# A change to a kernel

A Trainium2 kernel in raw Bass. Each change is traced through the code before it is run; then its result is given, and at the end why.

## The inputs

From the reference program:

~~~python
D_MODEL = 1024
BATCH = 1
SEQ = 256
DEPTH = 1
DEC_BATCH = 8
DEC_SEQ = 1
PAST_LEN = 256
PAGE_SIZE = 128
HEAD_DIM = 64
N_HEADS = D_MODEL // HEAD_DIM
ATTN_WIDTH = N_HEADS * HEAD_DIM
ROT_DIM = HEAD_DIM // 4
ROPE_THETA = 500000.0
MOBA_BLOCK = 256
MOBA_TOPK = 3
Q_CHUNK = 64
SSM_HEAD_DIM = 64
SSM_WIDTH = D_MODEL
SSM_HEADS = SSM_WIDTH // SSM_HEAD_DIM
SSM_GROUPS = 2
D_STATE = 128
CONV_W = 4
SSD_CHUNK = 128
CONV_DIM = SSM_WIDTH + 2 * SSM_GROUPS * D_STATE
MIX_WIDTH = ATTN_WIDTH + SSM_WIDTH
IN_COLS = 3 * ATTN_WIDTH + SSM_WIDTH + CONV_DIM + SSM_HEADS
PEER_HEADS = 8
PEER_NKEYS = 128
PEER_EXPERTS = PEER_NKEYS * PEER_NKEYS
PEER_QDIM = 256
PEER_TOPK = 16
PEER_CHUNK = 256
EPS = 1e-6
NEG_INF = -1e30
kernel_name = 'hybrid_moba_ssd_peer_step'
~~~

The reference program's inputs, by name, type and shape:

~~~text
x_prompt: float32 [1, 256, 1024]
x_sample: float32 [8, 1, 1024]
cache_k: float32 [1, 20, 128, 16, 64]
cache_v: float32 [1, 20, 128, 16, 64]
page_table: int32 [8, 2]
state_conv: float32 [1, 8, 3, 1536]
state_ssm: float32 [1, 8, 16, 64, 128]
g_mix: float32 [1, 1024]
w_in: float32 [1, 1024, 5648]
conv_w: float32 [1, 4, 1536]
conv_b: float32 [1, 1536]
dt_bias: float32 [1, 16]
a_log: float32 [1, 16]
d_skip: float32 [1, 16]
g_attn: float32 [1, 1024]
g_ssd: float32 [1, 1024]
w_out: float32 [1, 2048, 1024]
g_ffn: float32 [1, 1024]
peer_wq: float32 [1, 1024, 2048]
peer_keys: float32 [1, 8, 2, 128, 128]
peer_u: float32 [1, 16384, 1024]
peer_v: float32 [1, 16384, 1024]
g_final: float32 [1024]
~~~

## The kernel

This version passes the check below. Parts that the changes do not touch are left out, as marked.

~~~python
import math
from contextlib import ExitStack
import numpy as np
import concourse.bass as bass
from concourse import mybir
ALU = mybir.AluOpType
ACT = mybir.ActivationFunctionType
F32 = mybir.dt.float32
F32R = mybir.dt.float32r
BF16 = mybir.dt.bfloat16
U32 = mybir.dt.uint32
I32 = mybir.dt.int32
AX_X = mybir.AxisListType.X
P = 128
D = 1024
KD = D // P
TP = 256
NB = 8
NT = TP + NB
# ... lines 20 to 22 left out
NH = 16
# ... lines 24 to 27 left out
GROUPS = 2
# ... lines 29 to 31 left out
Q0, K0, V0 = (Z0 + KD * n for n in (1, 2, 3))
B0, C0 = X0 + KD, X0 + KD + GROUPS
PROJ = 4 * KD + CONV_CH
MIXC = 2 * KD
PH = 8
# ... lines 37 to 39 left out
HS, NS = 4, 6
SIDE, SPAN = 4, 32
NQ = NB // SIDE
SLOTS, KU, VU = 3, KD, 2 * NPG * NQ
WIN = 2 * NH - 2
N_IN, N_OUT, N_Q = PROJ, KD * MIXC // KD, 2 * PH
# ... lines 46 to 50 left out
PIECE = 4 * P
RAW = 8
HL = 4
# ... lines 54 to 69 left out
(P_GMIX, P_CW, P_CB, P_DSK, P_GAT, P_GSSD, P_GFFN, P_GFIN, P_DTB, P_ALOG) = np.cumsum(
    [0, KD, CONV_CH * CONV_W, CONV_CH, KD, KD, KD, KD, KD, 1]).tolist()
P_ALL = P_ALOG + 1
def constants():
# ... lines 74 to 94 left out
    sel = np.zeros((NH, KD, P), np.float32)
# ... lines 96 to 99 left out
def build(nc, t):
    ctx = ExitStack()
    with ctx:
        def sb(name, shape, dt=F32, where=ctx):
            return where.enter_context(nc.sbuf_tensor(name, shape, dt))
        def ps(name, where, shape=(P, 512)):
            return where.enter_context(nc.psum_tensor(name, list(shape), F32))
# ... lines 107 to 122 left out
        par = sb("par", [P, P_ALL])
# ... lines 124 to 134 left out
            def link(*ins):
                for x in ins:
                    x.then_inc(s, 1)
                n[0] += len(ins)
                eng.wait_ge(s, n[0])
# ... lines 140 to 142 left out
            def link(*ins):
                for x in ins:
                    x.then_inc(s, 1)
                n[0] += len(ins)
                eng.wait_ge(s, base + n[0])
# ... lines 148 to 156 left out
        mix = sb("mix", [P, MIXC, NT], where=st)
        with ExitStack() as early:
            proj = sb("proj", [P, PROJ, NT], where=early)
# ... lines 160 to 184 left out
        wo = sb("wo", [P, HL, 2, PIECE], F32R, where=st)
# ... lines 186 to 193 left out
        o6 = sb("o6", [P, KD, NB], where=st)
        ptab = sb("ptab", [1, NB * NPG], I32, where=st)
        def part(flat, at, *shape):
            n = math.prod(shape)
            names = "abcde"[:len(shape)]
            flat = flat[:, at:at + n]
            if len(shape) == 1:
                return flat
            return flat.rearrange(f"p ({' '.join(names)}) -> p {' '.join(names)}", **dict(zip(names[1:], shape[1:])))
        wide = bcb[:].rearrange("p a g b n -> p (a g b n)")
        sq, sel = part(wide, 0, KD, NT), part(wide[0:NH], KD * NT, KD, P)
# ... lines 205 to 207 left out
        val_slots = part(room, 0, SLOTS, SIDE, D // 2)
        spot = 0
        brow = part(room[0:NB], NS * D - 2 * GROUPS * P, 2 * GROUPS, P)
        cv = part(room, spot, 2, TP)
        old_s = part(room, spot + 2 * TP, CONV_CH, NB, CONV_W - 1)
        spot += 2 * TP + CONV_CH * NB * (CONV_W - 1)
        conv_s = part(room, spot, CONV_CH, NB, CONV_W)
        cs4 = part(room, spot + CONV_CH * NB * CONV_W, CONV_CH, NB, CONV_W)
        cvs = part(room, spot + 2 * CONV_CH * NB * CONV_W, CONV_CH, NB)
        dtw = part(att[0:NH], 0, 6, NT)
        tmp = part(att, 0, 2, NT)
        vtok = part(att, 2 * NT, TT, P)
        sc = part(att, 2 * NT + TP, 2, 3 * P)
        pt = part(att, 2 * NT + TP + 6 * P, 2, 3 * P)
        rr = part(att, 2 * NT + TP, 4, NT)
        cb, btok = part(ssd, 0, TT, GROUPS, P), part(ssd, 4 * P, TT, GROUPS, P)
        dec, wgt, xtok = part(ssd, 8 * P, 2, TP), part(ssd, 12 * P, 2, TP), part(ssd, 16 * P, TT, P)
        eb, cs, xw = part(ssd, 18 * P, 2, P), part(ssd, 20 * P, 2, P), part(ssd, 22 * P, TT, P)
        flat5, flatp, flath = (x[:].rearrange(f"p {n} -> p ({n})") for x, n in ((u5, "b n"), (up, "b n"), (hs, "s b n")))
        sel6 = part(wide, KD * NT, KD, P)
        q6w = part(rstd[:].rearrange("p a n -> p (a n)"), 0, 2, NB, WIN)
        pt6, p6 = part(flath, 0, NQ, NPG, P), part(flath, NQ * NPG * P, NQ, PAST)
        v6 = part(flath, NB * P, NQ, D)
        val_homes = [val_slots[:, s] for s in range(SLOTS)] + [part(flath, NB * P, SIDE, D // 2)]
        val_homes.append(part(xn[:].rearrange("p k n -> p (k n)"), 0, SIDE, D // 2))
        V_HOME = (2, 3, 4, 0, 1, 2, 4, 0)
        sq0 = part(flatp, 0, 3, NT)
        sq1 = part(ssd, 24 * P - 4 * NT, 4, NT)
        tmp6, fe6 = part(flath, 3 * NB * P, KD, NB), part(flath, 3 * NB * P + KD * NB, KD, 2, NB)
        def mix_half(x, k):
            if x == 0:
                return mixr[:, k]
            return mixs[:, k - KD // 2] if KD // 2 <= k < KD else mixr[:, MIXC + k if k < KD else MIXC + k - KD // 2]
        pj = [ps(f"pj{i}", st) for i in range(2)]
        hd = [ps(f"hd{i}", st) for i in range(2)]
        swb, bcp, xbp, yb = ps("swb", st), ps("bcp", st), ps("xbp", st), ps("yb", st)
        o6_bank = [(bcp, xbp), (swb, yb)]
        out_bank = [pj[0], pj[1], bcp, xbp, swb, yb, hd[1], hd[0]]
# ... lines 246 to 263 left out
        hs_full = [sem(f"hs_full{s}") for s in range(HS)]
        hs_out = [sem(f"hs_out{s}") for s in range(HS)]
        decayed, fed, st_done, ys_done = map(sem, ("decayed", "fed", "st_done", "ys_done"))
# ... lines 267 to 274 left out
        (unit_used, picked, zeroed, q_spread, qk6_ready, own_ready, own_copied, max6, exp6, sel6_in, pt6_ready, pts_ready, cleared6, diffs6, rates6, fe_ready, spread6,
         v6_ready, v6_masked, att_s) = map(sem, (
             "unit_used", "picked", "zeroed", "q_spread", "qk6_ready", "own_ready", "own_copied", "max6", "exp6", "sel6_in",
             "pt6_ready", "pts_ready", "cleared6", "diffs6", "rates6", "fe_ready", "spread6", "v6_ready", "v6_masked", "att_s"))
        sq_c, pre_p, pre_l, pre1, xg_done, early_out = map(sem, ("sq_c", "pre_p", "pre_l", "pre1", "xg_done", "early_out"))
        sums_read, o_hi, o_lo, o_used, mix_hi, mix_lo = map(sem, (
            "sums_read", "out_hi", "out_lo", "out_used", "mix_hi", "mix_lo"))
# ... lines 282 to 286 left out
        c_own = sem("c_own")
        HALF = NB // 4
        CT = [CONV_CH - 4 + n for n in range(4)] + list(range(KD))
        def mixer_sync(sp):
# ... lines 291 to 296 left out
            def out_tile(i):
                sp.wait_ge(o_lo, 2 * (i - N_IN - RING) + 2)
                sp.dma_start(ring[:, i % RING], t["w_ring"][i].rearrange("p (a b) -> p a b", a=KD)).then_inc(ring_full[i % RING], 16)
            def state(c):
                s = c % HS
                if c >= HS:
                    sp.wait_ge(hs_out[s], 16 * (c // HS))
                    sp.wait_ge(ys_done, c - HS + 1)
                sp.dma_start(hs[:, s], t["state_ssm"][:, c]).then_inc(hs_full[s], 16)
            def state_out(c):
                sp.wait_ge(st_done, c + 1)
                sp.dma_start(t["ssm_s"][:, c], hs[:, c % HS]).then_inc(hs_out[c % HS], 16)
            def page_of(b, g):
                return sp.value_load(ptab[0:1, b * NPG + g:b * NPG + g + 1], min_val=0, max_val=t["n_pool"] - 1)
            def keys(u, samples=range(SIDE)):
                cc, q, s = u // NQ, u % NQ, u % SLOTS
                if u >= SLOTS:
                    sp.wait_ge(unit_used, u - SLOTS + 1)
                for j in samples:
                    for g in range(NPG):
                        at = page_of(q * SIDE + j, g)
# ... lines 318 to 320 left out
            def values(n):
                q, m, g = n // (2 * NPG), n // NPG % 2, n % NPG
                if n == 1:
                    sp.wait_ge(ys_done, KD - 1)
                    for s in (1, 2):
                        sp.wait_ge(hs_out[s], 16 * (KD // HS))
# ... lines 327 to 330 left out
                for j in range(SIDE):
                    at = page_of(q * SIDE + j, g)
# ... lines 333 to 335 left out
            for i in range(CONV_CH):
                tile(i)
                if i == 3:
                    sp.dma_start(ptab[:], t["page_table"]).then_inc(ptab_in, 16)
                    sp.dma_start(sel, t["sel"]).then_inc(sel_in, 16)
                if 4 <= i < 4 + HS:
                    state(i - 4)
            sp.wait_ge(acs_kept, 16)
            def decay_rows(c):
# ... lines 345 to 347 left out
                sp.dma_start(bcx[:].rearrange("p j n -> p (j n)"), t["acs_rows"].rearrange("(c j) n -> c (j n)", j=2)[c:c + 1].broadcast_to([P, 2 * TP])
                             ).then_inc(bcx_in, 16)
            decay_rows(0)
            for c in range(KD):
                for n in range(4):
# ... lines 353 to 357 left out
                    if n == 3 and 2 <= c < KD - HS + 2:
                        state(c - 2 + HS)
# ... lines 360 to 372 left out
                        keys(7)
                        values(1)
                if c == 1:
                    sp.wait_ge(convs_done, 2)
                    store(sp, t["conv_s"], tail_s[:])
                    store(sp, t["conv_p"], tail_p[:])
            tile(N_IN)
            values(2)
            tile(N_IN + 1)
            values(4)
# ... lines 383 to 395 stand in the diff
            store(sp, t["v_out"], proj[:, V0:V0 + KD])
            sp.wait_ge(h1_done, KD)
            store(sp, t["ssm_p"], h1[:])
            sp.sem_inc(early_over, 1)
            for i in range(N_IN + RING + 2, N_IN + N_OUT + RING):
                out_tile(i)
            for s in range(HS):
                sp.wait_ge(hs_out[s], 16 * (KD // HS))
            sp.wait_ge(out_done, 16 * outs[0])
            mixer_outs.append(outs[0])
            sp.wait_ge(mixed_l, 1)
            sp.wait_ge(reopened, 1)
        def mixer_gpsimd(pool):
# ... lines 409 to 413 left out
            for c in range(KD):
                s, g = c % HS, c * GROUPS // KD
                pool.wait_ge(bc_in, 16)
                pool.wait_ge(st_done, c)
                for h in range(HALF, NB + HALF, HALF):
                    b = slice(h - HALF, h)
                    fed_in = nc.gpsimd.tensor_tensor(up[:, b], bcb[:, 0, g, b], xdt[:, c, b].unsqueeze(2).broadcast_to([P, HALF, P]),
# ... lines 421 to 424 left out
                for h in range(HALF, NB + HALF, HALF):
                    b = slice(h - HALF, h)
                    sums = nc.gpsimd.tensor_tensor(hs[:, s, b], hs[:, s, b], up[:, b], ALU.add)
                sums.then_inc(st_done, 1)
            def values(n):
                q, m, g = n // (2 * NPG), n // NPG % 2, n % NPG
                pool.wait_ge(unit_used, {0: KU - 2, 3: KU - 1}[n])
                for j in range(SIDE):
                    b = q * SIDE + j
# ... lines 434 to 438 left out
            pool.wait_ge(ptab_in, 16)
            for c in range(KD - 1):
                if c == KD - 2:
                    values(0)
                pool.wait_ge(o_copied, 2 * c + 2)
                to = sq_att[:, c and 1 + c % 2, 0:TP]
                nc.gpsimd.tensor_tensor(to, mix[:, c, 0:TP], mix[:, c, 0:TP], ALU.mult).then_inc(sq_c, 1)
                if c:
                    pool.wait_ge(sq_c, c + 1)
                    if c >= 2:
# ... lines 449 to 454 stand in the diff
                    pool.sem_clear(passing_nums)
                    pool.sem_inc(reopened, 1)
                pool.wait_ge(o_hi, n + 1)
                nc.gpsimd.tensor_tensor(wo[:, n % HL, 1], raw_o[:, n % RAW], wo[:, n % HL, 0].bitcast(F32), ALU.subtract
                                        ).then_inc(o_lo, 1)
        def mixer_tensor(pe):
            opened(pe, *ring_used)
            def tile(i):
                s = i % RING
                pe.wait_ge(ring_full[s], 16 * (i // RING) + 16)
# ... lines 465 to 480 left out
            nc.tensor.matmul(hd[0][:, 0:NT], ones, sq[:, 0], start=True, stop=True).then_inc(summed, 1)
            pe.wait_ge(wdt_in, 16)
            for k in range(KD):
                mm = nc.tensor.matmul(hd[1][0:NH, 0:NT], wdt[:, k], xg[:, k], start=(k == 0), stop=(k == KD - 1))
            mm.then_inc(dt_ready, 1)
            def scores(c):
# ... lines 487 to 492 left out
                for j in range(2):
                    nc.tensor.transpose(hd[j][:, 3 * P:4 * P], proj[:, V0 + c, j * P:(j + 1) * P], ident)
                for q0, q1, k1, at in ((0, P, P, 0), (P, TP, TP, P)):
                    for j in range(2):
                        r = slice(j * HD, (j + 1) * HD)
                        mm = nc.tensor.matmul(hd[j][:, at:at + k1], proj[r, Q0 + c, q0:q1], proj[r, K0 + c, 0:k1], start=True, stop=True)
                        if q0:
                            mm.then_inc(s_ready, 1)
            def turn_probs(c):
                for j in range(2):
                    pe.wait_ge(p_ready, 2 * c + j + 1)
                    for n in range(3):
                        mm = nc.tensor.transpose(hd[j][:, n * P:(n + 1) * P], sc[:, j, n * P:(n + 1) * P], ident)
                    mm.then_inc(p_turned, 1)
            def attend(c):
                for n, (k, at) in enumerate(((0, 0), (0, P), (1, P))):
                    for j in range(2):
                        r = slice(j * HD, (j + 1) * HD)
                        if n == 0:
                            pe.wait_ge(pt_copied, 2 * c + j + 1)
                        mm = nc.tensor.matmul(hd[j][r, at:at + P], vtok[:, k, r], pt[:, j, n * P:(n + 1) * P],
# ... lines 514 to 516 left out
            def expand(c):
# ... lines 518 to 522 left out
                for k in range(TT):
                    mm = nc.tensor.transpose(xbp[:, k * P:(k + 1) * P], proj[:, X0 + c, k * P:(k + 1) * P], ident)
                mm.then_inc(x_turned, 1)
            def ends(c):
                g = c * GROUPS // KD
# ... lines 528 to 531 left out
            def mixed(c):
# ... lines 533 to 538 left out
                for n, k in enumerate((0, 1, 1)):
                    for j in range(2):
                        r, at = slice(j * HD, (j + 1) * HD), j * TP + k * P
# ... lines 542 to 544 left out
            for i in range(1, CONV_CH):
                tile(i)
                if i == 6:
                    pe.wait_ge(acs_ready, 1)
                    for k in range(TT):
                        for j, src in enumerate((acs, dth, dtw[:, 4])):
                            at = (k * 3 + j) * NH
                            mm = nc.tensor.transpose(yb[:, at:at + NH], src[:, k * P:(k + 1) * P], cst[0:NH, C_ID:C_ID + NH])
# ... lines 553 to 555 left out
                    for c in range(KD):
                        mm = nc.tensor.matmul(swb[:, c * 2 * NB:(c + 1) * 2 * NB], sel[:, c], dd[:].rearrange("h a b -> h (a b)"),
                                              start=True, stop=True)
                    mm.then_inc(dd_done, 1)
                if i == 7:
                    pe.wait_ge(silu_done, 4)
                    for k in range(TT):
                        for g in range(GROUPS):
                            tk = slice(k * P, (k + 1) * P)
                            at = (k * GROUPS + g) * P
                            nc.tensor.matmul(bcp[:, at:at + P], proj[:, B0 + g, tk], proj[:, C0 + g, tk], start=True, stop=True)
                            mm = nc.tensor.transpose(xbp[:, at:at + P], proj[:, B0 + g, tk], ident)
# ... lines 568 to 570 left out
                    for n, at in enumerate((B0, B0 + 1, C0, C0 + 1)):
                        mm = nc.tensor.transpose(hd[0][0:NB, n * P:(n + 1) * P], proj[:, at, TP:NT], ident)
                    mm.then_inc(bc_ready, 1)
            def key_unit(u):
                cc, q, s = u // NQ, u % NQ, u % SLOTS
# ... lines 576 to 578 left out
                pe.wait_ge(key_full[s], 16 * SIDE * NPG * (u // SLOTS + 1))
                for x in range(2):
                    c = 2 * cc + x
                    for j in range(SIDE):
                        mm = nc.tensor.matmul(part((swb, bcp)[q][j * SPAN:j * SPAN + NH], 0, NPG, P),
                                              q6w[:, x, q * SIDE + j, NH - 2 - 2 * c:2 * NH - 2 - 2 * c],
# ... lines 585 to 605 left out
            def turn_sample_probs():
                pe.wait_ge(exp6, NQ)
                pe.wait_ge(pj_copied, N_IN - 1)
                for q in range(NQ):
# ... lines 610 to 612 left out
            def value_unit(n):
# ... lines 614 to 616 left out
                pe.wait_ge(val_full[n], 16 * SIDE)
                for j in range(SIDE):
                    mm = nc.tensor.matmul(o6_bank[q][m][j * SPAN:j * SPAN + NH], pt6[:, q, g, j * SPAN:j * SPAN + NH],
# ... lines 620 to 624 left out
            for c in range(KD):
                for j in range(SIDE):
                    mm = nc.tensor.matmul(pj[1][j * SPAN:j * SPAN + NH, OWN:OWN + NQ], pick[:, c], qk6[:, c, j::SIDE],
                                          start=(c == 0), stop=(c == KD - 1))
            mm.then_inc(own_ready, 1)
            def group_sums(n):
                pe.wait_ge(sq_s, n + 1)
                for k in range(4):
                    of = sq1[:, k] if n else sq0[:, k] if k < 3 else mix[:, KD - 1]
                    mm = nc.tensor.matmul(sum_bank[n][:, 0:NT], ones, of, start=(k == 0), stop=(k == 3))
                mm.then_inc(sum_s, 1)
            pe.wait_ge(y_done, KD)
            group_sums(0)
            turn_sample_probs()
            pe.wait_ge(own_copied, 1)
            group_sums(1)
            pe.wait_ge(h1_done, KD)
            value_unit(0)
# ... lines 643 to 664 stand in the diff
                    if half:
                        pe.wait_ge(mix_lo, a + 1)
                    pe.wait_ge(o_hi, n + 1)
                    for kind, (m, x) in enumerate(((0, 0), (0, 1), (1, 0))):
                        if m == 1:
                            pe.wait_ge(o_lo, n + 1)
                        for k in range(4):
                            mm = nc.tensor.matmul(out_bank[d][:, 0:NT], wo[:, n % HL, m, k * P:(k + 1) * P],
                                                  mix_half(x, half * KD + 4 * a + k),
                                                  start=(start and a + kind + k == 0), stop=(stop and a + kind + k == 6))
                    mm.then_inc(o_used, 1)
            def values(q):
                pe.wait_ge(v6_masked, 2 * q + 2)
                for c in range(KD):
                    at = c * NB + q * SIDE
                    mm = nc.tensor.matmul(hd[1][:, at:at + SIDE], v6[:, q, c * P:(c + 1) * P], row_of, start=True, stop=True)
                mm.then_inc(v6_ready, 1)
            def spread_rates():
                pe.wait_ge(fe_ready, 2 * NQ)
                pe.wait_ge(sel6_in, 16 * SIDE)
                for c in range(KD):
                    at = KD * NB + c * 2 * NB
                    mm = nc.tensor.matmul(hd[1][:, at:at + 2 * NB], sel6[:, c], fe[:].rearrange("p a b -> p (a b)"), start=True, stop=True)
                mm.then_inc(spread6, 1)
            def late_sums():
                pe.wait_ge(var_p, 1)
                pe.wait_ge(pre_l, 1)
                nc.tensor.matmul(hd[0][:, 0:NB], ones, rr[:, 3, 0:NB], start=True, stop=True).then_inc(sum_l, 1)
# ... lines 693 to 700 stand in the diff
            attend(KD - 1)
            pe.wait_ge(v6_masked, 2)
            out_half(N_IN + 2, 2, 1, True, False)
            pe.wait_ge(o_copied, 2 * KD)
            pe.wait_ge(pre_p, KD - 2)
# ... lines 706 to 711 stand in the diff
            values(0)
# ... lines 713 to 721 stand in the diff
            for d in range(6):
                out_half(N_IN + 7 + d, d, 0, False, True)
            out_half(N_IN + 13, 6, 0, False, True)
            pe.wait_ge(var_l, 1)
            out_half(N_IN + 14, 7, 1, True, False)
            out_half(N_IN + 15, 7, 0, False, True)
        def mixer_scalar(act):
            act.dma_start(par[:], t["par"]).then_inc(par_in, 16)
            act.dma_start(cst[:], t["cst"][:, 0:C_LAST]).then_inc(cst_in, 16)
            act.dma_start(wdt[:], t["w_dt"]).then_inc(wdt_in, 16)
# ... lines 732 to 738 left out
            def copy(i):
                at = CT[i] if i < CONV_CH else (Q0, K0, V0, Z0)[(i - CONV_CH) % 4] + (i - CONV_CH) // 4
                act.wait_ge(ring_used[i % RING], i // RING + 2)
                nc.scalar.copy(proj[:, at, :], pj[i % 2][:, 0:NT]).then_inc(pj_copied, 1)
            def silu(i):
                act.wait_ge(conv_done, i + 1)
                nc.scalar.activation(proj[:, CT[i], 0:TP], cv[:, i % 2], ACT.Silu, bias=par[:, P_CB + CT[i]:P_CB + CT[i] + 1]
                                     ).then_inc(silu_done, 1)
            def silu_samples(n):
                act.wait_ge(convs_done, n + 1)
                a, b = ((KD, CONV_CH), (0, KD))[n]
                nc.scalar.activation(proj[:, a:b, TP:NT], cvs[:, a:b], ACT.Silu).then_inc(silus_done, 1)
# ... lines 751 to 765 left out
            def probs_out(c):
                for j in range(2):
                    act.wait_ge(p_turned, 2 * c + j + 1)
                    nc.scalar.copy(pt[:, j], hd[j][:, 0:3 * P]).then_inc(pt_copied, 1)
            def attended(c):
                for j in range(2):
                    r = slice(j * HD, (j + 1) * HD)
                    act.wait_ge(o_ready, 2 * c + j + 1)
                    nc.scalar.copy(mix[r, c, 0:TP], hd[j][r, 0:TP]).then_inc(o_copied, 1)
# ... lines 775 to 780 left out
            nc.scalar.activation(par[0:NH, P_ALOG:P_ALOG + 1], par[0:NH, P_ALOG:P_ALOG + 1], ACT.Exp).then_inc(dt_b, 1)
# ... lines 782 to 798 left out
            for i in range(6, CONV_CH):
                if i == 8:
# ... lines 801 to 803 left out
                    nc.scalar.copy(brow.rearrange("b a n -> b (a n)"), hd[0][0:NB]).then_inc(bc_copied, 1)
                    act.wait_ge(bc_copied, 1)
                    act.dma_start(t["bc_rows"].rearrange("a b n -> b a n"), brow).then_inc(bc_kept, 16)
                if i == 10:
                    act.wait_ge(bc_kept, 16)
                    act.wait_ge(dd_done, 1)
                    act.dma_start(wide, t["bc_rows"].rearrange("(o a) b n -> o (a b n)", o=1).broadcast_to([P, 2 * GROUPS * NB * P])
# ... lines 811 to 815 left out
            def decay_state(c):
                s = c % HS
                act.wait_ge(hs_full[s], 16 * (c // HS) + 16)
# ... lines 819 to 828 left out
            def spread(c):
# ... lines 830 to 832 left out
                if c >= 2:
                    act.wait_ge(unit_used, NQ * (c // 2))
                for j in range(2):
                    r = slice(j * HD, (j + 1) * HD)
                    nc.scalar.copy(q6w[r, c % 2, :, NH - 2 + j], proj[r, Q0 + c, TP:NT]).then_inc(q_spread, 1)
            def gates(n):
                act.wait_ge(pj_copied, CONV_CH + 16 * n + 16)
                k = slice(Z0 + 4 * n, Z0 + 4 * n + 4)
                nc.scalar.activation(proj[:, k], proj[:, k], ACT.Silu).then_inc(z_done, 1)
            def squares(n):
                act.wait_ge(gated, n + 1)
                if n == 0:
                    act.wait_ge(st_done, KD)
                    nc.scalar.activation(sq0, mix[:, KD:KD + 3], ACT.Square)
                    nc.scalar.activation(mix[:, KD - 1], mix[:, KD + 3], ACT.Square).then_inc(sq_s, 1)
                else:
                    nc.scalar.activation(sq1, mix[:, KD + 4:MIXC], ACT.Square).then_inc(sq_s, 1)
# ... lines 850 to 871 left out
            def sample_exps(b):
                act.wait_ge(hs_out[0], 16 * (KD // HS))
# ... lines 874 to 876 left out
            def out_high(first, end):
                for n in range(first, end):
                    s = n // 2 % RING
                    act.wait_ge(ring_full[s], 16 * ((N_IN + n // 2) // RING) + 16)
                    if n >= HL:
                        act.wait_ge(o_used, n - HL + 1)
                    nc.scalar.copy(wo[:, n % HL, 0], raw_o[:, n % RAW]).then_inc(o_hi, 1)
            gates(1)
            squares(0)
            for b in range(NQ):
# ... lines 887 to 891 left out
            act.wait_ge(hs_out[0], 16 * (KD // HS))
            nc.scalar.copy(pt6.rearrange("p q g n -> p (q g n)"), pj[0][:, 0:NQ * PAST]).then_inc(pts_ready, 1)
            for n in range(GROUPS):
                act.wait_ge(var_s, n + 1)
                nc.scalar.activation(tmp[:, n], tmp[:, n], ACT.Sqrt).then_inc(root_s, 1)
                if n == 0:
                    act.wait_ge(sum_s, 2)
                    out_high(0, 2)
            for n in range(2):
                act.wait_ge(mixed_s, 4 * n + 4)
                nc.scalar.copy(mixr[:, KD + 4 * n:KD + 4 * n + 4], mix[:, KD + 4 * n:KD + 4 * n + 4]).then_inc(mix_hi, 1)
            out_high(2, 4)
            act.sem_inc(early_over, 1)
            exps(KD - 1)
            out_high(4, 6)
# ... lines 907 to 909 left out
            act.wait_ge(o_copied, 2 * KD)
            act.wait_ge(ys_done, KD)
            nc.scalar.activation(sq_att[:, KD - 1, 0:TP], mix[:, KD - 1, 0:TP], ACT.Square).then_inc(sq_p, 1)
            out_high(6, 8)
            act.wait_ge(var_p, 1)
            nc.scalar.activation(rr[:, 0, 0:TP], rr[:, 0, 0:TP], ACT.Sqrt).then_inc(root_p, 1)
            out_high(8, 10)
            for n in range(2):
                act.wait_ge(mixed_p, 4 * n + 4)
                nc.scalar.copy(mixr[:, 4 * n:4 * n + 4, 0:TP], mix[:, 4 * n:4 * n + 4, 0:TP]).then_inc(mix_hi, 1)
# ... lines 920 to 932 stand in the diff
            def mark(ins):
                ins.then_inc(own, 1)
                count[0] += 1
                return count[0]
            def link(*ins):
                for x in ins:
                    n = mark(x)
                dve.wait_ge(own, n)
            link(nc.vector.memset(pick[:], 0.0))
            for j in range(2):
                nc.vector.memset(pick[j * HD:(j + 1) * HD].rearrange("p c h -> p (c h)")[:, j::NH + 2], 1.0).then_inc(picked, 1)
            dve.wait_ge(par_in, 16)
            for n in range(4):
                dve.wait_ge(x_in[n], 16)
                for k in (2 * n, 2 * n + 1):
                    nc.vector.tensor_scalar(xg[:, k], res[:, k], par[:, P_GMIX + k:P_GMIX + k + 1], None, ALU.mult).then_inc(xg_done, 1)
                if n:
                    dve.wait_ge(squared, n + 1)
                    link(nc.vector.tensor_tensor(sq[:, 0:2], sq[:, 0:2], sq[:, 2 * n:2 * n + 2], ALU.add))
            nc.vector.tensor_tensor(sq[:, 0], sq[:, 0], sq[:, 1], ALU.add).then_inc(pre1, 1)
            dve.wait_ge(summed, 1)
            link(nc.vector.tensor_scalar(rstd[:, 1], hd[0][:, 0:NT], 1.0 / D, EPS, ALU.mult, ALU.add))
            nc.vector.reciprocal(rstd[:, 0], rstd[:, 1]).then_inc(var1, 1)
            dve.wait_ge(root1, 1)
            def evict_early(i):
                dve.wait_ge(ring_used[i], 2)
                nc.vector.tensor_tensor(proj[:, CT[i]], pj[i][:, 0:NT], rstd[:, 0], ALU.mult).then_inc(early_out, 1)
            evict_early(0)
            def conv(i):
                c = CT[i]
                to = cv[:, i % 2]
                cw = [par[:, P_CW + c * CONV_W + j:P_CW + c * CONV_W + j + 1] for j in range(CONV_W)]
# ... lines 965 to 967 left out
                link(nc.vector.tensor_scalar(to, proj[:, c, 0:TP], cw[3], None, ALU.mult))
                for j in (1, 2):
                    link(nc.vector.scalar_tensor_tensor(out=to[:, j:TP], in0=proj[:, c, 0:TP - j], scalar=cw[3 - j],
                                                        in1=to[:, j:TP], op0=ALU.mult, op1=ALU.add))
                nc.vector.tensor_copy(tail_p[:, c], proj[:, c, TP - 3:TP])
                nc.vector.scalar_tensor_tensor(out=to[:, 3:TP], in0=proj[:, c, 0:TP - 3], scalar=cw[0],
                                               in1=to[:, 3:TP], op0=ALU.mult, op1=ALU.add).then_inc(conv_done, 1)
            def conv_samples(n):
                a, b = ((KD, CONV_CH), (0, KD))[n]
                dve.wait_ge(old_in, 16)
                link(nc.vector.tensor_copy(conv_s[:, a:b, :, 0:CONV_W - 1], old_s[:, a:b]),
                     nc.vector.tensor_copy(conv_s[:, a:b, :, 3], proj[:, a:b, TP:NT]))
                nc.vector.tensor_copy(tail_s[:, a:b], conv_s[:, a:b, :, 1:CONV_W])
                cwb = par[:, P_CW + a * CONV_W:P_CW + b * CONV_W].rearrange("p (c w) -> p c w", w=CONV_W).unsqueeze(2).broadcast_to(
                    [P, b - a, NB, CONV_W])
                link(nc.vector.tensor_tensor(cs4[:, a:b], conv_s[:, a:b], cwb, ALU.mult))
                link(nc.vector.tensor_reduce(cvs[:, a:b], cs4[:, a:b], AX_X, ALU.add))
                nc.vector.tensor_tensor(cvs[:, a:b], cvs[:, a:b], par[:, P_CB + a:P_CB + b].unsqueeze(2).broadcast_to([P, b - a, NB]),
                                        ALU.add).then_inc(convs_done, 1)
            x, ab, e, u, w, q = (dtw[:, j] for j in range(6))
            dve.wait_ge(dt_ready, 1)
            link(nc.vector.tensor_tensor(x, hd[1][0:NH, 0:NT], rstd[0:NH, 0], ALU.mult))
            link(nc.vector.tensor_scalar(x, x, par[0:NH, P_DTB:P_DTB + 1], None, ALU.add))
            nc.vector.scalar_tensor_tensor(out=ab, in0=x, scalar=-1.0, in1=x, op0=ALU.mult, op1=ALU.max).then_inc(dt_a, 1)
            for half in range(2):
                k = slice(half * KD // 2, (half + 1) * KD // 2)
                nc.vector.tensor_tensor(xn[:, k], xg[:, k], rstd[:, 0].unsqueeze(1).broadcast_to([P, KD // 2, NT]), ALU.mult
# ... lines 995 to 998 left out
            nc.vector.tensor_scalar(u, e, 1.0, None, ALU.add).then_inc(dt_c, 1)
# ... lines 1000 to 1005 left out
            link(nc.vector.tensor_tensor(w, w, ab, ALU.add))
            link(nc.vector.scalar_tensor_tensor(out=dth[:], in0=x, scalar=0.0, in1=w, op0=ALU.max, op1=ALU.add))
            link(nc.vector.tensor_scalar(u, dth[:], par[0:NH, P_ALOG:P_ALOG + 1], -1.0, ALU.mult, ALU.mult),
# ... lines 1009 to 1011 left out
            for k in range(TT):
                link(nc.vector.tensor_tensor_scan(acs[:, k * P:(k + 1) * P], u[:, k * P:(k + 1) * P],
                                                  q[:, k * P:(k + 1) * P], 0.0, ALU.add, ALU.add))
# ... lines 1015 to 1027 left out
            nc.vector.tensor_copy(tokh[:].rearrange("p k j h -> p (k j h)"), yb[:, 0:TT * 3 * NH]).then_inc(tok_copied, 1)
# ... lines 1029 to 1037 left out
            for k in range(TT):
                at = k * GROUPS * P
                nc.vector.tensor_tensor(cb[:, k], bcp[:, at:at + GROUPS * P].rearrange("p (g t) -> p g t", g=GROUPS),
                                        cmask.unsqueeze(1).broadcast_to([P, GROUPS, P]), ALU.mult).then_inc(cb_copied, 1)
                nc.vector.tensor_copy(btok[:, k], xbp[:, at:at + GROUPS * P].rearrange("p (g t) -> p g t", g=GROUPS)
# ... lines 1043 to 1048 left out
            def ssd_in(c):
# ... lines 1050 to 1052 left out
                for k in range(TT):
                    te = tokh[:, k, 2, 2 * c:2 * c + 2].unsqueeze(2).broadcast_to([P, 2, HD])
# ... lines 1055 to 1063 left out
            def ssd_weights(c):
                g = c * GROUPS // KD
                for j in range(2):
# ... lines 1067 to 1072 left out
                    ins = nc.vector.tensor_tensor(cs[:, j], eb[:, j], proj[:, C0 + g, P:TP], ALU.mult)
                ins.then_inc(w_ready, 1)
            def ssd_state(c):
                dve.wait_ge(h0_copied, c + 1)
                for j in range(2):
                    f = slice(j * HD, (j + 1) * HD)
                    ins = nc.vector.scalar_tensor_tensor(out=h1[:, c, f], in0=h0[:, f], scalar=eb[:, j, P - 1:P],
                                                         in1=xbp[:, TP + P + j * HD:TP + P + (j + 1) * HD],
                                                         op0=ALU.mult, op1=ALU.add)
                ins.then_inc(h1_done, 1)
            def ssd_out(c):
                dve.wait_ge(y_ready, c + 1)
                for j in range(2):
                    r = slice(j * HD, (j + 1) * HD)
                    ins = nc.vector.scalar_tensor_tensor(out=mix[r, c + KD, 0:TP], in0=proj[r, c + X0, 0:TP],
                                                         scalar=par[r, P_DSK + c:P_DSK + c + 1], in1=yb[r, j * TP:(j + 1) * TP],
                                                         op0=ALU.mult, op1=ALU.add)
                ins.then_inc(y_done, 1)
            def sample_out(c):
                g = c * GROUPS // KD
                dve.wait_ge(st_done, c + 1)
                dve.wait_ge(bc_in, 16)
                link(nc.vector.tensor_tensor(u5[:], hs[:, c % HS], bcb[:, 1, g], ALU.mult))
                link(nc.vector.tensor_reduce(mix[:, c + KD, TP:NT], u5[:], AX_X, ALU.add))
                nc.vector.scalar_tensor_tensor(out=mix[:, c + KD, TP:NT], in0=proj[:, c + X0, TP:NT],
                                               scalar=par[:, P_DSK + c:P_DSK + c + 1], in1=mix[:, c + KD, TP:NT],
                                               op0=ALU.mult, op1=ALU.add).then_inc(ys_done, 1)
            def rope(c, n):
# ... lines 1101 to 1104 left out
                turned = mark(nc.vector.stream_shuffle(tmp[:, 1], proj[:, at, :], TURN))
                nc.vector.tensor_tensor(tmp[:, 0], proj[:, at, :], rope_c, ALU.mult).then_inc(sw_free, 1)
# ... lines 1107 to 1109 left out
                nc.vector.tensor_tensor(proj[:, at, :], tmp[:, 0], tmp[:, 1], ALU.add).then_inc(qk_ready, 1)
            def gate(n):
                dve.wait_ge(z_done, n + 1)
                dve.wait_ge(y_done, 4 * n + 4)
                dve.wait_ge(ys_done, 4 * n + 4)
                k = slice(KD + 4 * n, KD + 4 * n + 4)
                nc.vector.tensor_tensor(mix[:, k], mix[:, k], proj[:, Z0 + 4 * n:Z0 + 4 * n + 4], ALU.mult).then_inc(gated, 1)
            def masked(c):
                at = []
                for j in range(2):
                    dve.wait_ge(s_ready, 2 * c + j + 1)
                    at.append(mark(nc.vector.tensor_tensor(sc[:, j], hd[j][:, 0:3 * P], amask, ALU.add)))
# ... lines 1122 to 1126 left out
                for j in range(2):
                    nc.vector.tensor_copy(vtok[:, j], hd[j][:, 3 * P:4 * P])
# ... lines 1129 to 1132 left out
            for c in range(KD):
# ... lines 1134 to 1137 left out
                if c == 0:
                    dve.wait_ge(silus_done, 2)
                    dve.wait_ge(dds_done, 1)
                    nc.vector.tensor_tensor(xdt[:], proj[:, X0:X0 + KD, TP:NT], dds[:, :, 1], ALU.mult).then_inc(xdt_done, 1)
# ... lines 1142 to 1145 left out
                if c == KD - 1:
                    dve.wait_ge(qk_ready, 2 * KD)
                    nc.vector.tensor_tensor(qk6[:], proj[:, Q0:Q0 + KD, TP:NT], proj[:, K0:K0 + KD, TP:NT], ALU.mult
# ... lines 1149 to 1152 left out
                    link(*[nc.vector.tensor_reduce(s6[:, 0, q:q + 1], (swb, bcp)[q][:, 0:PAST], AX_X, ALU.max) for q in range(NQ)])
# ... lines 1154 to 1159 left out
            nc.vector.tensor_copy(s6[:, 3], pj[1][:, OWN:OWN + NQ]).then_inc(own_copied, 1)
            def sample_rates():
                dve.wait_ge(exp6, NQ)
# ... lines 1163 to 1167 left out
            def sample_factors():
                dve.wait_ge(rates6, 1)
                link(nc.vector.tensor_tensor(s6[:, 7], s6[:, 2], s6[:, 4], ALU.mult))
                link(nc.vector.tensor_tensor(s6[:, 7], s6[:, 7], s6[:, 5], ALU.add))
                link(nc.vector.reciprocal(s6[:, 7], s6[:, 7]))
                link(*[nc.vector.tensor_tensor(s6[:, 4 + x], s6[:, 4 + x], s6[:, 7], ALU.mult) for x in range(2)])
                for x in range(2):
                    for q in range(NQ):
                        nc.vector.tensor_scalar(fe[:, x, q * SIDE:(q + 1) * SIDE], row_of, s6[:, 4 + x, q:q + 1], None, ALU.mult
                                                ).then_inc(fe_ready, 1)
            def ssd_scaled(n):
                dve.wait_ge(root_s, n + 1)
                for k in range(4 * n, 4 * n + 4):
# ... lines 1181 to 1192 stand in the diff
                dve.wait_ge(mix_hi, at)
                k = slice(4 * n, 4 * n + 4)
                return nc.vector.tensor_tensor(to[:, :, cols], mix[:, k, cols], mixr[:, k, cols].bitcast(F32), ALU.subtract)
            lows = [mixr[:, MIXC:MIXC + 4], mixs, mixr[:, MIXC + 4:MIXC + 8], mixr[:, MIXC + 8:MIXC + 12]]
            for n in (2, 3):
                mix_low(n - 1, n, lows[n], slice(0, NT)).then_inc(mix_lo, 1)
            def values_kept(q):
                dve.wait_ge(unit_used, KU + 2 * NPG * (q + 1))
                dve.wait_ge(hs_out[1 + q], 16 * (KD // HS))
                for m, bank in enumerate(o6_bank[q]):
                    nc.vector.tensor_tensor(part(v6[:, q], m * 4 * P, NH // 2, HD), part(bank, 0, NH // 2, HD),
                                            head_of[:, m * NH // 2:(m + 1) * NH // 2].unsqueeze(2).broadcast_to([P, NH // 2, HD]),
                                            ALU.mult).then_inc(v6_masked, 1)
# ... lines 1206 to 1240 stand in the diff
            dve.wait_ge(mixed_l, 1)
            for n in (0, 1):
                mix_low(5, n, lows[n], slice(TP, NT)).then_inc(mix_lo, 1)
        st.close()
        for x in passing:
            nc.release_semaphore(passing[x])
        N_U = NPIECE // 2
        MT = TT * P
        LATE = NKEY - R0
        with ExitStack() as s8:
# ... lines 1251 to 1261 left out
            wz = sb("wz", [P, NB, NQ], where=s8)
# ... lines 1263 to 1265 left out
            rows8 = part(head, 0, NB, D)
            xb, prod = part(head, NB * D, 2, D), part(head, (NB + 2) * D, D)
            gfin, y10 = part(head, (NB + 3) * D, D), part(head, (NB + 4) * D, TILES, D)
            sqd = part(head, (NB + 4 + TILES) * D, D)
# ... lines 1270 to 1299 left out
            sq8, xs = part(head, 0, KD, NT), part(head, KD * NT, KD, NT)
# ... lines 1301 to 1308 left out
            sib = [part(bank[6], 0, 2, PH + 1, TOPK), part(bank[7], P, 2, PH + 1, TOPK)]
# ... lines 1310 to 1330 left out
            base, freed = (N_IN + N_OUT) // RING, N_IN // RING
            order = [("q", 0), ("q", 1), ("s", 0), ("q", 2), ("s", 1), ("q", 3), ("s", 2), ("s", 3)]
            with nc.Block() as block:
                @block.sync
                def _(sp):
                    mixer_sync(sp)
                    sp.dma_start(keyt, t["keys"]).then_inc(keys_in, 16)
                    for i in range(RING, N_Q):
# ... lines 1339 to 1343 left out
                        sp.dma_start(ring[:, s], t["w_ring"][N_IN + N_OUT + i].rearrange("p (a b) -> p a b", a=KD)).then_inc(ring_full[s], 16)
# ... lines 1345 to 1379 left out
                    for b in range(NB):
# ... lines 1381 to 1386 left out
                        sp.dma_start(xb[:, b % 2], t["x_rows"][b:b + 1].broadcast_to([P, D])).then_inc(x_in8[b % 2], 16)
# ... lines 1388 to 1392 left out
                    for n in range(2 * TT + 2):
                        half = n % 2
                        cols = slice(half * (D // 2), (half + 1) * (D // 2))
                        sp.wait_ge(y10_done, n + 1)
                        if n < 2:
                            for j in range(SIDE):
                                store(sp, t["y_out"][TP + j:NT:SIDE, cols], y10[j * SPAN:j * SPAN + NQ, TT, cols])
# ... lines 1400 to 1755 left out
                def _(dve):
                    mixer_vector(dve)
                    for d in range(KD):
                        i = 7 + d if d < 7 else 2 * d + 1
                        dve.wait_ge(o_used, 2 * i + 2)
                        nc.vector.tensor_tensor(res[:, d, :], res[:, d, :], out_bank[d][:, 0:NT], ALU.add).then_inc(res_done, 1)
# ... lines 1762 to 1770 left out
                    for n in range(BR):
                        w = BW // BR
                        nc.vector.tensor_scalar(bkey[:, n, 0:w], iota[:, 0:w], float(n * w), None, ALU.add).then_inc(cleared, 1)
# ... lines 1774 to 1777 left out
                    nc.vector.tensor_tensor(sq8[:, 0], sq8[:, 0], sq8[:, 1], ALU.add).then_inc(pre8, 1)
# ... lines 1779 to 1856 left out
                    nc.vector.scalar_tensor_tensor(out=eidx[:], in0=ig[:, 0, TP:NT], scalar=float(P), in1=ig[:, 1, TP:NT],
                                                   op0=ALU.mult, op1=ALU.add).then_inc(eidx_done, 1)
# ... lines 1859 to 1900 left out
                    def dot(b):
# ... lines 1902 to 1904 left out
                        nc.vector.tensor_reduce(hdot[:, 0, b:b + 1], prod, AX_X, ALU.add).then_inc(dot_done, 1)
# ... lines 1906 to 1952 left out
def kernel(**inputs):
# ... lines 1954 to 1966 left out
    cst, sel = constants()
    par = np.zeros((P, P_ALL), np.float32)
# ... lines 1969 to 2019 left out
~~~

## The check

Each version is built for the chip and then run in the instruction-level simulator with its race detector on. The run must end, and the outputs must be finite and agree with the reference within bounds. A version can fail by a data race, a semaphore race, a deadlock, NaN or inf, wrong values, a read of memory that it has not written, or a refusal by the build. The simulator fills memory that was never written with NaN and refuses most reads of bytes that still belong to an earlier tile.

## Change 1, to the kernel above

~~~diff
--- before.py
+++ after.py
@@ -383,13 +383,10 @@
             for i in range(N_IN + 2, N_IN + RING):
                 tile(i)
             state_out(KD - 1)
-            sp.wait_ge(ys_done, KD)
             for n in range(5, VU):
                 values(n)
             for i in range(N_IN + RING, N_IN + RING + 2):
                 out_tile(i)
-            for j in range(SIDE):
-                sp.dma_start(sel6[j * SPAN:j * SPAN + NH], t["sel"]).then_inc(sel6_in, 16)
             sp.wait_ge(qk_ready, 2 * KD)
             store(sp, t["k_out"], proj[:, K0:K0 + KD])
             sp.wait_ge(pj_copied, N_IN)
@@ -449,6 +446,9 @@
                         pool.wait_ge(pre_p, c - 1)
                     nc.gpsimd.tensor_tensor(sq_att[:, 0, 0:TP], sq_att[:, 0, 0:TP], to, ALU.add).then_inc(pre_p, 1)
             values(3)
+            pool.wait_ge(ys_done, KD)
+            for j in range(SIDE):
+                pool.dma_start(sel6[j * SPAN:j * SPAN + NH], t["sel"]).then_inc(sel6_in, 16)
             for n in range(2 * N_OUT):
                 if n == 8:
                     pool.wait_ge(early_over, 4)
@@ -643,22 +643,21 @@
             value_unit(1)
             value_unit(2)
             value_unit(3)
-            def out_first(d):
-                for a in range(2):
-                    pe.wait_ge(mix_hi, a + 1)
-                    pe.wait_ge(o_hi, a + 1)
-                    for m in range(2):
-                        if m == 1:
-                            pe.wait_ge(o_lo, a + 1)
-                        for k in range(4):
-                            nc.tensor.matmul(out_bank[d][:, 0:NT], wo[:, a, m, k * P:(k + 1) * P], mix_half(0, KD + 4 * a + k),
-                                             start=(a + m + k == 0), stop=False)
-                for a in range(2):
-                    pe.wait_ge(mix_lo, a + 1)
+            def out_first(d, a):
+                pe.wait_ge(mix_hi, a + 1)
+                pe.wait_ge(o_hi, a + 1)
+                for m in range(2):
+                    if m == 1:
+                        pe.wait_ge(o_lo, a + 1)
                     for k in range(4):
-                        mm = nc.tensor.matmul(out_bank[d][:, 0:NT], wo[:, a, 0, k * P:(k + 1) * P], mix_half(1, KD + 4 * a + k),
-                                              start=False, stop=False)
-                    mm.then_inc(o_used, 1)
+                        nc.tensor.matmul(out_bank[d][:, 0:NT], wo[:, a, m, k * P:(k + 1) * P], mix_half(0, KD + 4 * a + k),
+                                         start=(a + m + k == 0), stop=False)
+            def out_first_low(d, a):
+                pe.wait_ge(mix_lo, a + 1)
+                for k in range(4):
+                    mm = nc.tensor.matmul(out_bank[d][:, 0:NT], wo[:, a, 0, k * P:(k + 1) * P], mix_half(1, KD + 4 * a + k),
+                                          start=False, stop=False)
+                mm.then_inc(o_used, 1)
             def out_half(i, d, half, start, stop, rows=(0, 1)):
                 for a in rows:
                     n = 2 * (i - N_IN) + a
@@ -693,8 +692,11 @@
             pe.sem_inc(early_over, 1)
             pe.wait_ge(pj_copied, N_IN)
             pe.wait_ge(sums_read, 2)
-            out_first(0)
+            out_first(0, 0)
             value_unit(4)
+            out_first(0, 1)
+            for a in range(2):
+                out_first_low(0, a)
             out_half(N_IN + 1, 1, 1, True, False)
             turn_probs(KD - 1)
             value_unit(5)
@@ -706,6 +708,7 @@
             pe.wait_ge(sq_p, 1)
             nc.tensor.matmul(hd[0][:, 0:TP], ones, sq_att[:, 0, 0:TP], start=True, stop=False)
             nc.tensor.matmul(hd[0][:, 0:TP], ones, sq_att[:, KD - 1, 0:TP], start=False, stop=True).then_inc(sum_p, 1)
+            spread_rates()
             value_unit(6)
             out_half(N_IN + 3, 3, 1, True, False, (0,))
             value_unit(7)
@@ -713,9 +716,8 @@
             out_half(N_IN + 3, 3, 1, False, False, (1,))
             values(1)
             out_half(N_IN + 4, 4, 1, True, False)
-            spread_rates()
+            late_sums()
             out_half(N_IN + 5, 5, 1, True, False)
-            late_sums()
             pe.wait_ge(att_s, 1)
             out_half(N_IN + 6, 6, 1, True, False)
             pe.wait_ge(mix_lo, 6)
@@ -920,13 +922,12 @@
             out_high(10, 12)
             act.wait_ge(att_s, 1)
             nc.scalar.activation(sq_att[:, :, TP:NT], mix[:, 0:KD, TP:NT], ACT.Square).then_inc(sq_l, 1)
-            out_high(12, 15)
+            out_high(12, 14)
             act.wait_ge(var_l, 1)
             nc.scalar.activation(rr[:, 0, TP:NT], rr[:, 0, TP:NT], ACT.Sqrt).then_inc(root_l, 1)
-            out_high(15, 16)
             act.wait_ge(mixed_l, 1)
             nc.scalar.copy(mixr[:, 0:KD, TP:NT], mix[:, 0:KD, TP:NT]).then_inc(mix_hi, 1)
-            out_high(16, 2 * N_OUT)
+            out_high(14, 2 * N_OUT)
         def mixer_vector(dve):
             own = c_own
             count = [0]
@@ -1181,12 +1182,14 @@
                     nc.vector.scalar_tensor_tensor(out=mix[:, KD + k], in0=mix[:, KD + k], scalar=par[:, P_GSSD + k:P_GSSD + k + 1],
                                                    in1=tmp[:, n], op0=ALU.mult, op1=ALU.mult).then_inc(mixed_s, 1)
             dve.wait_ge(qk_ready, 2 * KD)
-            for n in range(GROUPS):
+            def group_var(n):
                 dve.wait_ge(sum_s, n + 1)
                 nc.vector.tensor_scalar(tmp[:, n], sum_bank[n][:, 0:NT], GROUPS / D, EPS, ALU.mult, ALU.add).then_inc(sums_read, 1)
                 dve.wait_ge(sums_read, n + 1)
                 nc.vector.reciprocal(tmp[:, n], tmp[:, n]).then_inc(var_s, 1)
+            group_var(0)
             ssd_scaled(0)
+            group_var(1)
             ssd_scaled(1)
             dve.sem_inc(early_over, 1)
             def mix_low(at, n, to, cols):
@@ -1206,35 +1209,34 @@
             masked(KD - 1)
             values_kept(0)
             recips(KD - 1)
+            sample_factors()
             dve.wait_ge(pt_copied, 2 * KD)
             dve.wait_ge(o_ready, 2 * KD)
             dve.wait_ge(sum_p, 1)
             link(nc.vector.tensor_scalar(rr[:, 0, 0:TP], hd[0][:, 0:TP], 1.0 / D, EPS, ALU.mult, ALU.add))
             nc.vector.reciprocal(rr[:, 0, 0:TP], rr[:, 0, 0:TP]).then_inc(var_p, 1)
+            dve.wait_ge(spread6, 1)
+            dve.wait_ge(hs_out[3], 16 * (KD // HS))
+            link(nc.vector.tensor_copy(fe6, part(hd[1], KD * NB, KD, 2, NB)))
+            link(nc.vector.tensor_tensor(o6[:], proj[:, V0:V0 + KD, TP:NT], fe6[:, :, 1], ALU.mult))
             values_kept(1)
-            sample_factors()
             dve.wait_ge(root_p, 1)
             for k in range(KD):
                 nc.vector.scalar_tensor_tensor(out=mix[:, k, 0:TP], in0=mix[:, k, 0:TP], scalar=par[:, P_GAT + k:P_GAT + k + 1],
                                                in1=rr[:, 0, 0:TP], op0=ALU.mult, op1=ALU.mult).then_inc(mixed_p, 1)
+            dve.wait_ge(v6_ready, NQ)
+            link(nc.vector.tensor_tensor(tmp6, part(hd[1], 0, KD, NB), fe6[:, :, 0], ALU.mult))
+            nc.vector.tensor_tensor(mix[:, 0:KD, TP:NT], tmp6, o6[:], ALU.add).then_inc(att_s, 1)
             for n in (0, 1):
                 mix_low(n + 3, n, lows[n], slice(0, TP)).then_inc(mix_lo, 1)
-            dve.wait_ge(spread6, 1)
-            dve.wait_ge(hs_out[3], 16 * (KD // HS))
-            link(nc.vector.tensor_copy(fe6, part(hd[1], KD * NB, KD, 2, NB)))
-            dve.wait_ge(v6_ready, NQ)
-            link(nc.vector.tensor_tensor(o6[:], proj[:, V0:V0 + KD, TP:NT], fe6[:, :, 1], ALU.mult),
-                 nc.vector.tensor_tensor(tmp6, part(hd[1], 0, KD, NB), fe6[:, :, 0], ALU.mult))
-            nc.vector.tensor_tensor(mix[:, 0:KD, TP:NT], tmp6, o6[:], ALU.add).then_inc(att_s, 1)
             dve.wait_ge(sq_l, 1)
             nc.vector.tensor_reduce(rr[:, 3, 0:NB], sq_att[:, :, TP:NT].rearrange("p k b -> p b k"), AX_X, ALU.add).then_inc(pre_l, 1)
+            dve.wait_ge(att_s, 1)
+            link(nc.vector.tensor_tensor(tmp6, mix[:, 0:KD, TP:NT], par[:, P_GAT:P_GAT + KD].unsqueeze(2).broadcast_to([P, KD, NB]),
+                                         ALU.mult))
             dve.wait_ge(sum_l, 1)
             link(nc.vector.tensor_scalar(rr[:, 0, TP:NT], hd[0][:, 0:NB], 1.0 / D, EPS, ALU.mult, ALU.add))
             nc.vector.reciprocal(rr[:, 0, TP:NT], rr[:, 0, TP:NT]).then_inc(var_l, 1)
-            dve.wait_ge(att_s, 1)
-            dve.wait_ge(hs_out[3], 16 * (KD // HS))
-            link(nc.vector.tensor_tensor(tmp6, mix[:, 0:KD, TP:NT], par[:, P_GAT:P_GAT + KD].unsqueeze(2).broadcast_to([P, KD, NB]),
-                                         ALU.mult))
             dve.wait_ge(root_l, 1)
             nc.vector.tensor_tensor(mix[:, 0:KD, TP:NT], tmp6, rr[:, 0, TP:NT].unsqueeze(1).broadcast_to([P, KD, NB]), ALU.mult
                                     ).then_inc(mixed_l, 1)
~~~

### Trace

1. The diff, in order.
- SP: the `ys_done >= KD` wait and the four `sel6` DMAs (`sel6_in`) are removed.
- Pool: the same wait and DMAs now follow `values(3)`.
- PE: `out_first` is split into `out_first(d, a)` and `out_first_low` around `value_unit(4)` (bank pj[0], `o_used`). `spread_rates` moves before `value_unit(6)` (hd[1] columns 64:192). `late_sums` moves before `out_half(N_IN + 5)`.
- ACT: `out_high(12,15)/(15,16)/(16,..)` becomes `(12,14)/(14,..)` (`o_hi`, `wo`).
- DVE: `group_var(1)` moves after `ssd_scaled(0)`. `sample_factors`, the `fe6` copy, the `o6` product, the `att_s` block and the last `tmp6` product all move earlier.

2. SP loses a wait. Do `values(5..7)` need it? `V_HOME` gives homes 2, 4, 0: two `room` slots and `xn`. None lies in `bcb` or `hs`. `ys_done` guards reads of `bcb` and `hs`. `values(2)` and `values(4)` already fill `xn` and `room` without it. Some `values` waits are left out, but they are unchanged. `state_out(KD-1)` has its own `st_done` wait.

3. Pool DMA into `sel6`. It covers columns 2112:3136 of `wide` (4096 wide), on 16 rows at partitions 0, 32, 64 and 96. Who last reads those bytes? Pool's `fed_in` reads `bcb`, and the DMA queue is not ordered behind Pool's compute by issue alone. However, `sums` of c=7 raises `st_done` to 8, DVE's `sample_out(7)` waits on it, reads `bcb[:, 1, g]` and raises `ys_done` to 8. The new Pool wait needs 8, so both readers are closed. The operation is a plain copy on the software queue, with no transpose. The count is 4 * 16 = 64, which `spread_rates` awaits. Home 3 and home 2 are elsewhere. The definition of `sq_att` is left out.

4. Can Pool stall there? DVE reaches `ys_done = 8` before its gating code, and nothing there needs `o_lo`. PE needs `o_lo = 1` only in `out_first(0, 0)`. No cycle.

5. `out_first`. The start flag falls on a=m=k=0 only. `value_unit(4)` uses q=1, m=0, bank swb, so the open group in pj[0] is undisturbed. a=1 uses `wo` slot 1, `o_hi >= 2`, `mix_hi >= 2`. The low passes give `o_used` 1 and 2, the old total. ACT's n=4 and n=5 need 1 and 2 and come after `out_high(2,4)`, which needs none. The `mix_lo` 1, 2 increments follow from DVE after `ssd_scaled(1)`.

6. `group_var`. PE waits `sums_read >= 2` before `out_first`, and DVE now raises the second one after `ssd_scaled(0)`. That needs `root_s = 1`, from ACT after `var_s = 1`. ACT then waits `sum_s = 2`, which PE raises in `group_sums(1)`, before its `sums_read` wait. DVE next reads sum bank 1, `var_s` becomes 2, and ACT goes on. Does `ssd_scaled(0)` overwrite an input of `group_sums(1)`? It writes `mix[:, KD:KD+4]`; group 1 reads `sq1`. Group 0's direct input `mix[:, KD-1]` is not touched. Closed.

7. `spread_rates` early. `fe_ready` comes from `sample_factors`, now before DVE's `sum_p` wait; it depends on `rates6`, not on later PE work. hd[1] held `attend(7)`; PE has waited `o_copied >= 2 * KD`. DVE's `spread6` wait comes before `values_kept(1)`, and PE raises `spread6` before `value_unit(7)`. The chain goes forward.

8. The `fe6` copy. DVE reads hd[1] columns 64:192 after `spread6`. PE then runs `value_unit(6)`, half of tile 3, `value_unit(7)` and `values(0)`, which writes hd[1] columns 0:64. Does anything order that write after the read? `values(0)` waits `v6_masked >= 2`, raised by `values_kept(0)`, before the copy. No printed line orders the pair; only `values(1)`, through `v6_masked >= 4`, is behind the copy.

9. Weight of step 8. The bytes are disjoint. `start=True` clears bits, not data, so `fe6` stays right. The Trainium skill's PSUM page says a collision is two engines on one bank and quadrant at the same time, disjoint columns included. In time, PE has two value units of four 512-column matmuls and six 264-column matmuls between, while DVE has a 256-column scale and reciprocal and then a 128-column copy. An overlap is improbable. A detector that demanded order for a whole bank would still object. The kernel appears to have a like pair already: the `own_ready` matmuls write pj[1] at `OWN`, while `pj_copied >= N_IN` is awaited only later; left-out lines may hold a wait, so this is weak evidence. The suspicion stays open.

10. `fe6` and `tmp6` memory. They begin at flat offset 3072 of `hs`, slot 3, 192 elements. The `hs_out[3] >= 32` wait moved along and stands before the first write. DVE's own last read of slot 3 was linked. `v6` ends at 3072. `o6` is its own tensor. `link` closes `fe6` before use.

11. The `att_s` block. The `v6_ready = 2` wait follows both `values` calls, so `tmp6` reads finished columns 0:64. PE's next write to hd[1] is `out_half(N_IN + 6)`, after `att_s`. The write to `mix[:, 0:KD, TP:NT]` is disjoint from `mix_low(3..4)` on 0:TP. The later `tmp6` rewrite waits `att_s`; the final `mix` write is behind `sq_l`, so ACT's square has read it.

12. `late_sums` and `out_high`, with numbers. ACT's n=11 needs `o_used >= 8`, reached after tile 3's two rows. Then `att_s` and `sq_l`; DVE raises `pre_l`. PE after tile 4 (`o_used` 10) does `late_sums`; it waits `var_p`, so hd[0] is free. ACT's n=12, 13 need 9 and 10: met. DVE gets `sum_l`, raises `var_l`; ACT takes the root. PE tiles 5 and 6 need `o_hi` 12 and 14: both precede the `var_l` wait. n=14 needs `o_used` 11, from tile 5. PE's `mix_lo >= 6` needs `mixed_l`, then `mix_hi = 5`, before `out_high(14..)`. No cycle.

13. Clears. Pool clears at n=8 after `early_over = 4`. SP, PE, ACT and DVE still add theirs after the early waits printed; Pool's own new `ys_done` wait precedes it.

14. Weighing. No certain fault was found: every moved wait is met, bytes are owned, counts agree. The riskiest new access is DVE's `fe6` read of hd[1] against `values(0)`. No line orders it; only disjoint columns and the intervening matmuls protect it. If a failure comes, it is a bank conflict there. The forecast is a pass.

Verdict before the run: it passes the check (chance of passing: 70 in 100).

### Result

The version failed with a data race.

~~~text
PsumBankConflict: PSUM bank conflict (core 0): PE WRITE(hd1) and the earlier DVE READ(hd1) both use PSUM bank 3, partitions 0-31, and nothing orders them: the earlier instruction is DVE instruction #480 and engine PE is only synchronized with DVE instructions through #477.
Prior Instruction I-12274 : DVE TensorCopy wait:S[hs_out3]>=32 out=[dt.float32@hs_set+3136:[[4096, 128], [1, 128]]] in=[dt.float32@hd1_set+64:[[512, 128], [1, 128]]]  update:S[c_own]++1
Current Instruction I-4119 :  PE Matmult wait:S[v6_masked]>=2 out=[dt.float32@hd1_set:[[512, 128], [1, 4]]] in=[dt.float32@cmx_set+1056:[[1064, 128], [1, 4]], dt.float32@hs_set+1024:[[4096, 128], [1, 128]]] start_tensor_calc=True stop_tensor_calc=True tile_size=(128, 128) tile_position=(0, 0) 
~~~

## Trying a fix

Step 8 found it. DVE #480 is the `fe6` copy, reading hd1+64; the PE write to hd1+0 is the first matmul of `values(0)`, whose `v6_masked` >= 2 predates the copy, leaving PE synchronized through #477 only. A third `v6_masked` count supplies the order without a new semaphore.

~~~diff
--- before.py
+++ after.py
@@ -713,6 +713,7 @@
             out_half(N_IN + 3, 3, 1, True, False, (0,))
             value_unit(7)
+            out_half(N_IN + 3, 3, 1, False, False, (1,))
+            pe.wait_ge(v6_masked, 3)
             values(0)
-            out_half(N_IN + 3, 3, 1, False, False, (1,))
             values(1)
             out_half(N_IN + 4, 4, 1, True, False)
~~~

The third `v6_masked` count comes from `values_kept(1)`, behind the `link` that completes the `fe6` copy, so hd[1] is free. PE has already issued `spread_rates` and `value_unit(7)`, which that count needs, so no cycle appears. The swapped row of tile 3 needs only `o_hi` 8, raised before ACT waits `var_p`. The remaining risk is a second bank conflict among moved accesses, perhaps in left-out lines; a pass is likelier. Chance of passing: 84 in 100.

The patched version passed the check.

The pass confirms that a third `v6_masked` count orders `values(0)` behind the copy; the version was not run on a chip. This cures the fault. It gives up the start of `values(0)` before `values_kept(1)`; the row swap was not tested alone. Moving `values(0)` beside `values(1)`, behind count 4, would also serve. "Synchronized through #477 only" does not come from the `v6_masked` wait: it fits the `fe_ready >= 2 * NQ` wait in `spread_rates()`, whose DVE increments come after `v6_masked` 2 and before the copy. "Needs only `o_hi` 8" omits `mix_lo` 2 and `o_lo` 8.

## Why change 1 failed

The Trainium skill's PSUM page decides it: two engines on one bank and quadrant must be ordered, even on disjoint columns. Before the change `spread_rates()` followed `values(1)`, so the `spread6` wait put both `values` calls ahead of the copy. That page reports `PSUM_COLLISION` and wrong read data when accesses coincide. On a chip the unordered copy could meet this; how often was not measured.

The trace in hindsight. Step 8 found the exact pair and wrote "No printed line orders the pair". Step 9 then called the overlap "improbable" and left it open, and step 14 forecast a pass. It assumed that intervening PE work could stand in for a wait, although it had just stated the bank rule including disjoint columns. The patched version passed once a wait stood there.

Step 9's count was also wrong. `out_half` with one row runs three kinds of four matmuls, so 12 matmuls of 264 columns, not six. The larger count changes no ordering. Its remark that `start=True` clears bits and not data answers accumulation, not a collision. The `own_ready` comparison was weak evidence from another bank and ordered nothing here.

Step 7 checked that `spread6` leads forward without asking what its old place after `values(1)` had protected.

Step 3 wrongly counts Pool's `fed_in` among the readers of the bytes of `sel6`: it reads `bcb[:, 0]`, columns 0:2048 of `wide`, below column 2112. This did no harm, since the `ys_done` wait covers the true reader, `bcb[:, 1, g]` in `sample_out`.

To carry over. When a matmul group that signals a reader moves ahead of other matmuls into the same PSUM bank and quadrant, check that those later writes wait for the read or that the read waits for them. Neither disjoint columns nor intervening work replaces that wait.
